# A change to a kernel

A Trainium2 kernel in Tile. Each change is traced through the code before it is run; then its result is given, and at the end why.

## The inputs

From the reference program:

~~~python
D_MODEL = 2048
BATCH = 1
SEQ = 256
DEPTH = 1
D_MIX = D_MODEL
D_POOL = D_MIX // 2
POOL_WINDOWS = (2, 4, 8, 16)
N_POOL_GROUPS = len(POOL_WINDOWS)
POOL_GROUP = D_POOL // N_POOL_GROUPS
D_ATTN = D_MIX - D_POOL
HEAD_DIM = 128
N_HEADS = D_ATTN // HEAD_DIM
IDX_HEADS = 16
IDX_DIM = 64
TOPK_MAX = 256
Q_BLOCK = 128
D_FF = 5632
CONV_WIDTH = 3
EPS = 1e-6
D_IN = D_POOL + 3 * D_ATTN + IDX_HEADS * IDX_DIM + IDX_DIM + IDX_HEADS
DEPTH_2 = 2
N_MIXERS = 2
N_FOX_LAYERS = (DEPTH_2 + 1) // 2
N_RET_LAYERS = DEPTH_2 // 2
FOX_HEAD_DIM = 128
FOX_HEADS = D_MODEL // FOX_HEAD_DIM
FOX_WIDTH = FOX_HEADS * FOX_HEAD_DIM
FOX_BLOCK = 128
FOX_IN_COLS = 4 * FOX_WIDTH + FOX_HEADS
RET_QK_DIM = 256
RET_HEADS = D_MODEL // RET_QK_DIM
RET_V_DIM = 2 * RET_QK_DIM
RET_QK_WIDTH = RET_HEADS * RET_QK_DIM
RET_V_WIDTH = RET_HEADS * RET_V_DIM
RET_CHUNK = 128
RET_IN_COLS = 2 * RET_QK_WIDTH + 2 * RET_V_WIDTH
ROPE_BASE = 10000.0
LN_EPS = 1e-5
GN_EPS = 1e-6
QK_EPS = 1e-6
def setup_inputs(seed=0):
    out = dict(first_inputs(seed))
    for name, value in second_inputs(seed + 1).items():
        if name != "x":
            out[name + "_2"] = value
    return out
def setup_inputs(seed=0):
    import zlib
    import numpy as np
    out = dict(_drawn_inputs(seed))
    spreads = {}
    factors = {'pool_scale': 4.675,
     'q_norm_g': 8.0,
     'k_norm_g': 8.0,
     'ffn_norm_g': 4.061,
     'conv_b': 8.0,
     'fox_b_f_2': 3.858,
     'fox_q_gain_2': 8.0,
     'fox_k_gain_2': 8.0}
    for name, (base, spread) in spreads.items():
        noise = np.random.default_rng([zlib.crc32(name.encode()), seed]).standard_normal(out[name].shape)
        drawn = base * np.exp(spread * noise) if base else spread * noise
        out[name] = jnp.asarray(drawn.astype(out[name].dtype))
    for name, factor in factors.items():
        out[name] = (out[name] * factor).astype(out[name].dtype)
    return out
~~~

## The kernel

This version passes the check below.

~~~python
import math
from contextlib import ExitStack, contextmanager
from collections import deque
from functools import partial
import numpy as np
import concourse.bass as bass
import concourse.tile as tile
from concourse import mybir
from concourse._compat import with_exitstack
from concourse.masks import make_identity
F32 = mybir.dt.float32
FR = mybir.dt.float32r
I32 = mybir.dt.int32
AF = mybir.ActivationFunctionType
OP = mybir.AluOpType
AX = mybir.AxisListType
P = 128
D = 2048
S = 256
DFF = 5632
NJ = DFF // P
EPS = 1e-6
LN_EPS = 1e-5
ALPHA = (2.0 * 2) ** 0.25
WINDOWS = (2, 4, 8, 16)
TOPK = 64
MASKED = -3.0e38
MARK = -3.3e38
BIG = 1.0e30
UE = 1024
SLOTS = 11
V = {}
def _columns():
    at = 0
    for name, n in (
        ("g_attn", 16), ("g_ffn", 16), ("pool_s", 8),
        ("gq1", 1), ("gk1", 1), ("gq2", 1), ("gk2", 1),
        ("cw", 3 * 2 * NJ), ("cb", 2 * NJ), ("bf", 16),
    ):
        V[name] = (at, n)
        at += n
    return at
NV = _columns()
C = {}
def _constants():
    at = 0
    for name, n in (("tri", 128), ("cm", 128), ("pen", 128), ("rcnt", 64), ("cos", 256), ("sin", 256)):
        C[name] = (at, n)
        at += n
    return at
NC_ = _constants()
@with_exitstack
def block(ctx: ExitStack, tc: tile.TileContext, a, out):
    nc = tc.nc
    mm = nc.tensor.matmul
    act = nc.scalar.activation
    v_ = nc.vector
    const = ctx.enter_context(tc.tile_pool(name="const", bufs=1))
    hp = ctx.enter_context(tc.tile_pool(name="hid", bufs=6))
    ap_ = ctx.enter_context(tc.tile_pool(name="acts", bufs=SLOTS))
    wp = ctx.enter_context(tc.tile_pool(name="wts", bufs=1))
    sp = ctx.enter_context(tc.tile_pool(name="small", bufs=2))
    accp = ctx.enter_context(tc.tile_pool(name="acc", bufs=4, space=bass.MemoryType.PSUM))
    trp = ctx.enter_context(tc.tile_pool(name="tr", bufs=2, space=bass.MemoryType.PSUM))
    atp = ctx.enter_context(tc.tile_pool(name="at", bufs=2, space=bass.MemoryType.PSUM))
    n_ = [0]
    def nm(s):
        n_[0] += 1
        return f"{s}_{n_[0]}"
    temps = []
    @contextmanager
    def part():
        with tc.tile_pool(name=nm("part"), bufs=2, reuse_waits="tile") as pool:
            temps.append(pool)
            yield
        temps.pop()
    def H(shape=(P, 2048), dt=F32):
        return hp.tile(list(shape), dt, tag="A", name=nm("H"))
    def A(shape=(P, 2048), dt=F32):
        return ap_.tile(list(shape), dt, tag="A", name=nm("A"))
    def T(shape, tag, bufs=2, dt=F32):
        return temps[-1].tile(list(shape), dt, tag=tag, bufs=bufs, name=nm(tag))
    def sm(shape, tag, bufs=2, dt=F32):
        return sp.tile(list(shape), dt, tag=tag, bufs=bufs, name=nm(tag))
    def acc():
        return accp.tile([P, 512], F32, tag="acc", name=nm("acc"))
    def tr():
        return trp.tile([P, 512], F32, tag="tr", name=nm("tr"))
    def at_():
        return atp.tile([P, 512], F32, tag="at", name=nm("at"))
    vec = const.tile([P, NV], F32, name="vec")
    nc.scalar.dma_start(vec, a["vecs"])
    ident = const.tile([P, P], F32, name="ident")
    make_identity(nc, ident)
    cst = const.tile([P, NC_], F32, name="cst")
    nc.scalar.dma_start(cst, a["consts"])
    ones = const.tile([P, P], F32, name="ones")
    nc.gpsimd.memset(ones, 1.0)
    def vc(name, i=0, n=1):
        o = V[name][0] + i
        return vec[:, o:o + n]
    def cc(name):
        o, n = C[name]
        return cst[:, o:o + n]
    def unit(src, slot=False):
        n = src.shape[-1]
        raw = wp.tile([P, n], F32, tag="raw", bufs=3, name=nm("raw"))
        nc.sync.dma_start(raw, src)
        if slot:
            w = A((P, 2, n), FR)
            h, l = w[:, 0], w[:, 1]
        else:
            h = wp.tile([P, n], FR, tag="wh", bufs=4, name=nm("wh"))
            l = wp.tile([P, n], FR, tag="wl", bufs=4, name=nm("wl"))
        nc.scalar.copy(h, raw)
        v_.tensor_sub(l, raw, h.bitcast(F32))
        return h, l
    beside = (deque(), deque())
    done = set()
    def add(name, gen, line=1):
        def run():
            yield from gen
            done.add(name)
        beside[line].append(run())
    def step():
        for q in beside:
            if q and next(q[0], done) is done:
                q.popleft()
    def need(*names):
        while not done.issuperset(names):
            assert any(beside)
            step()
    waiting = []
    def run_waiting(n=0):
        while len(waiting) > n:
            waiting.pop(0)()
    def gemm_w(src, k0, kt, evac, chunks, lag=0, extra=False, before=None):
        nk = 4 * len(kt)
        ku = UE // 512
        nu = nk // ku
        def job(c, u, t, h, l, ps):
            if u == 0:
                ps[t] = acc()
            for i in range(ku):
                k = u * ku + i
                xh = kt[k // 4][:, k % 4, 0, t * P:(t + 1) * P]
                xl = kt[k // 4][:, k % 4, 1, t * P:(t + 1) * P]
                hs, ls = h[:, i * 512:(i + 1) * 512], l[:, i * 512:(i + 1) * 512]
                mm(ps[t], xh, hs, start=k == 0, stop=False)
                mm(ps[t], xh, ls, start=False, stop=False)
                mm(ps[t], xl, hs, start=False, stop=k == nk - 1)
            if u == nu - 1:
                evac(c, t, ps[t])
        for c in chunks:
            ps = [None, None]
            for u in range(nu):
                if before is not None:
                    before(c, u)
                h, l = unit(src[k0 + c * nu + u], extra and u % 2 == 1)
                job(c, u, 0, h, l, ps)
                waiting.append(partial(job, c, u, 1, h, l, ps))
                run_waiting(lag)
                step()
    def both(f):
        held = {}
        def g(c, t, ps):
            held.setdefault(c, []).append(ps)
            if t:
                f(c, held.pop(c))
        return g
    def gemm_x(src, b, kt):
        return gemm_xs(src, [b], kt)[0]
    def gemm_xs(src, blocks, kt, before=None):
        ps = [acc() for _ in blocks]
        ku = UE // P
        nu = 16 // ku
        for u in range(nu):
            if before is not None and u == nu // 2:
                before()
            for b, p in zip(blocks, ps):
                h, l = unit(src[b * nu + u])
                for i in range(ku):
                    k = u * ku + i
                    x = kt[k // 4][:, k % 4]
                    xx = x.rearrange("p a t -> p (a t)")
                    if k == 15:
                        mm(p[:, 0:S], l[:, i * P:(i + 1) * P], x[:, 0], start=False, stop=False)
                    mm(p, h[:, i * P:(i + 1) * P], xx, start=k == 0, stop=k == 15)
                    if k < 15:
                        mm(p[:, 0:S], l[:, i * P:(i + 1) * P], x[:, 0], start=False, stop=False)
                step()
        return ps
    def join(ps, out_):
        b = T((P, S), "half", 2)
        nc.scalar.copy(b, ps[:, S:2 * S])
        v_.tensor_add(out_, ps[:, 0:S], b)
    def rsqrt(v, shape, eps, scale=None):
        n = shape[1]
        w = sm(shape, f"rs_w{n}")
        v_.tensor_scalar(w, v, scale if scale is not None else 1.0, eps, op0=OP.mult, op1=OP.add)
        y = sm(shape, f"rs_y{n}", dt=I32)
        v_.tensor_scalar(y, w.bitcast(I32), 1, None, op0=OP.logical_shift_right)
        v_.tensor_scalar(y, y, -1.0, float(0x5F3759DF), op0=OP.mult, op1=OP.add)
        r = y.bitcast(F32)
        for i in range(3):
            q = sm(shape, f"rs_q{n}")
            v_.tensor_mul(q, r, r)
            v_.scalar_tensor_tensor(q, q, 0.5 if i < 2 else -0.5, w, op0=OP.mult, op1=OP.mult)
            z = sm(shape, f"rs_r{n}", bufs=4)
            v_.scalar_tensor_tensor(z, q, -1.5 if i < 2 else 1.5, r, op0=OP.add, op1=OP.mult)
            r = z
        return r
    def split(dst, k, n, src):
        s = src.rearrange("p (k t) -> p k t", k=n)
        h, l = dst[:, k:k + n, 0, :], dst[:, k:k + n, 1, :]
        nc.scalar.copy(h, s)
        v_.tensor_sub(l, s, h.bitcast(F32))
    def transposed(src_t, c, ps, j):
        for t in range(2):
            nc.tensor.transpose(ps[:, j * S + t * P:j * S + (t + 1) * P], src_t[t][:, c * P:(c + 1) * P], ident)
    def transposed_k(src, ps):
        for t in range(2):
            nc.tensor.transpose(ps[:, t * P:(t + 1) * P], src[:, t * P:(t + 1) * P], ident)
    def mm3(out_, xh, xl, wh, wl, first=True, last=True):
        mm(out_, xh, wh, start=first, stop=False)
        mm(out_, xh, wl, start=False, stop=False)
        mm(out_, xl, wh, start=False, stop=last)
    def KT():
        return A((P, 4, 2, S), FR)
    def HT():
        return H((P, 4, 2, S), FR)
    ph = ExitStack()
    ph.enter_context(part())
    xt = [H() for _ in range(2)]
    hT = [HT() for _ in range(4)]
    xT = {}
    def first(c, u):
        if u == 7:
            tokens()
        i, j = divmod(u, 4)
        if j == 0:
            xT[i] = A((P, 8, S))
        src = xT[i][:, 2 * j:2 * j + 2]
        nc.sync.dma_start(src, a["xT"][:, 2 * u:2 * u + 2, :])
        for j in range(2):
            k = 2 * u + j
            g = vc("g_attn", k)
            hk = hT[k // 4][:, k % 4]
            act(hk[:, 0, :], src[:, j], AF.Copy, scale=g)
            v_.scalar_tensor_tensor(hk[:, 1, :], src[:, j], g, hk[:, 0, :].bitcast(F32), op0=OP.mult, op1=OP.subtract)
    r1 = sm((P, 2), "r1", 1)
    rb = const.tile([P, S], F32, name="rb")
    def broadcast(r, dst):
        ps = tr()
        for t in range(2):
            nc.tensor.transpose(ps[:, t * P:(t + 1) * P], r[:, t:t + 1].to_broadcast([P, P]), ident)
        nc.scalar.copy(dst, ps[:, :S])
    def factors(ss, r):
        s2 = sm((P, 2), "ssum")
        v_.tensor_reduce(s2, ss, axis=AX.X, op=OP.add)
        v_.tensor_copy(r, rsqrt(s2, (P, 2), EPS, 1.0 / D))
        broadcast(r, rb)
    def tokens():
        ss = sm((P, 2, 4), "ss")
        for t in range(2):
            nc.sync.dma_start(xt[t], a["x"][t * P:(t + 1) * P, :])
        for t in range(2):
            for i in range(4):
                junk = T((P, 512), "ps", 2)
                act(junk, xt[t][:, i * 512:(i + 1) * 512], AF.Square, accum_out=ss[:, t, i:i + 1])
        factors(ss, r1)
    v1 = {}
    def ev_v1(c, t, ps):
        if t == 0:
            v1[c] = A((P, 2, 2, 512), FR)
        act(v1[c][:, 0, t], ps, AF.Copy, scale=r1[:, t:t + 1])
        v_.scalar_tensor_tensor(v1[c][:, 1, t], ps, r1[:, t:t + 1], v1[c][:, 0, t].bitcast(F32), op0=OP.mult, op1=OP.subtract)
    gemm_w(a["w_v1"], 0, hT, ev_v1, [0], before=first)
    kw = T((P, S), "pu", 2)
    join(gemm_x(a["w_ix"], 0, hT), kw)
    v_.tensor_mul(kw, kw, rb)
    khl = T((P, 2, S), "pdd", 1, dt=FR)
    kh, kl = khl[:, 0], khl[:, 1]
    for e in range(2):
        rows = slice(64 * e, 64 * e + 64)
        nc.scalar.copy(kh[rows], kw[0:64])
        v_.tensor_sub(kl[rows], kw[0:64], kh[0:64].bitcast(F32))
    wx = sm((P, 2, 16), "wx", 1)
    r2 = sm((P, 2), "r2", 1)
    v_.tensor_scalar(r2, r1, 1.0 / 32.0, None, op0=OP.mult)
    ps = tr()
    transposed_k(kw, ps)
    for t in range(2):
        act(wx[:, t], ps[:, t * P + 64:t * P + 80], AF.Copy, scale=r2[:, t:t + 1])
    pen = T((P, 384), "pen1", 1)
    isc = T((P, 384), "pd", 1)
    def index_scores(b, qs):
        yield
        for e in range(2):
            h = 2 * b + e
            rows = slice(64 * e, 64 * e + 64)
            p = at_()
            for o, t, n in ((0, 0, P), (P, 1, S)):
                ts = slice(t * P, (t + 1) * P)
                mm(p[:, o:o + n], qs[e][:, ts], kh[:, 0:n], start=True, stop=False)
                mm(p[:, o:o + n], qs[e][rows, ts], kl[rows, 0:n], start=False, stop=True)
            rel = T((P, 384), "sm", 2)
            act(rel, p[:, :384], AF.Relu)
            for t, cols in ((0, slice(0, P)), (1, slice(P, 384))):
                w = wx[:, t, h:h + 1]
                if h == 0:
                    v_.tensor_scalar(isc[:, cols], rel[:, cols], w, None, op0=OP.mult)
                else:
                    v_.scalar_tensor_tensor(isc[:, cols], rel[:, cols], w, isc[:, cols], op0=OP.mult, op1=OP.add)
    for b in range(8):
        qx = T((P, S), "yf", 2)
        join(gemm_x(a["w_qx"], b, hT), qx)
        qs = []
        for e in range(2):
            rows, others = slice(64 * e, 64 * e + 64), slice(64 - 64 * e, 128 - 64 * e)
            q = T((P, S), "pT", 2, dt=FR)
            nc.scalar.copy(q[rows], qx[rows])
            v_.tensor_sub(q[others], qx[rows], q[rows].bitcast(F32))
            qs.append(q)
        add(("index", b), index_scores(b, qs))
    def choose():
        mneg = T((P, P), "half", 2)
        v_.tensor_scalar(mneg, cc("cm"), -MASKED, MASKED, op0=OP.mult, op1=OP.add)
        for cols, diag in ((slice(0, P), slice(0, P)), (slice(P, 384), slice(S, 384))):
            v_.tensor_mul(isc[:, diag], isc[:, diag], cc("cm"))
            v_.tensor_add(isc[:, diag], isc[:, diag], mneg)
            cur = isc[:, cols]
            for r in range(TOPK // 8):
                m8 = sm((P, 8), "m8", 4)
                v_.max(m8, cur)
                n = cols.stop - cols.start
                nxt = T((P, n), "ps", 2)
                v_.match_replace(nxt, m8, cur, MARK)
                cur = nxt
                if r % 2:
                    yield
            v_.tensor_scalar(pen[:, cols], cur, MARK, None, op0=OP.is_equal)
            v_.tensor_mul(pen[:, diag], pen[:, diag], cc("cm"))
        v_.tensor_scalar(pen, pen, -BIG, BIG, op0=OP.mult, op1=OP.add)
    add("choose", choose())
    def normed_stats(ps, tmp):
        for t in range(2):
            act(tmp[:, t], ps[t], AF.Square)
        s2 = sm((P, 8), "s2")
        v_.tensor_reduce(s2, tmp[:, 0:2].rearrange("p a (h d) -> p (a h) d", d=P), axis=AX.X, op=OP.add)
        return s2
    def factors_of(s2, scale, rin):
        c, eps = (1.0, EPS * P) if scale else (1.0 / P, EPS)
        if rin is None:
            return rsqrt(s2, (P, 8), eps, c)
        f = sm((P, 2), "rin2")
        v_.tensor_mul(f, rin, rin)
        m = sm((P, 8), "s2m")
        for t in range(2):
            v_.tensor_scalar(m[:, 4 * t:4 * t + 4], s2[:, 4 * t:4 * t + 4], f[:, t:t + 1], None, op0=OP.mult)
        r = rsqrt(m, (P, 8), eps, c)
        o = sm((P, 8), "s2o", 4)
        for t in range(2):
            v_.tensor_scalar(o[:, 4 * t:4 * t + 4], r[:, 4 * t:4 * t + 4], rin[:, t:t + 1], None, op0=OP.mult)
        return o
    def heads(src, gain, dst):
        yield
        for hp in range(2):
            p = tr()
            for j in range(2):
                transposed([src[:, 0], src[:, 1]], 2 * hp + j, p, j)
            h = dst[:, 0, 2 * hp:2 * hp + 2, :].rearrange("p h t -> p (h t)")
            l = dst[:, 1, 2 * hp:2 * hp + 2, :].rearrange("p h t -> p (h t)")
            act(h, p, AF.Copy, scale=gain)
            v_.scalar_tensor_tensor(l, p, gain, h.bitcast(F32), op0=OP.mult, op1=OP.subtract)
            yield
    def heads_q(name, ps, gain, dst, rin=None):
        tmp = A((P, 4, 512))
        for t in range(2):
            nc.scalar.copy(tmp[:, 2 + t], ps[t])
        r = factors_of(normed_stats(ps, tmp), True, rin)
        add(name, heads(tmp[:, 2:4], gain, dst))
        return r
    def heads_k(name, ps, gain, dst, rin=None):
        tmp = A((P, 4, 512))
        r = factors_of(normed_stats(ps, tmp), False, rin)
        kn = tmp[:, 2:4]
        for t in range(2):
            v_.tensor_tensor(kn[:, t].rearrange("p (h d) -> p h d", d=P), ps[t].rearrange("p (h d) -> p h d", d=P),
                             r[:, 4 * t:4 * t + 4].unsqueeze(2).to_broadcast([P, 4, P]), op=OP.mult)
        add(name, heads(kn, gain, dst))
    def scores(q, k, rq, penalty):
        p = at_()
        mm3(p[:, 0:P], q[0][:, 0:P], q[1][:, 0:P], k[0][:, 0:P], k[1][:, 0:P])
        mm3(p[:, P:384], q[0][:, P:S], q[1][:, P:S], k[0], k[1])
        s = T((P, 384), "sm", 2)
        mx = sm((P, 2), "mx", 4)
        sums = sm((P, 2), "sums", 4)
        pr = T((P, 384), "pr", 2)
        for t, cols in ((0, slice(0, P)), (1, slice(P, 384))):
            v_.scalar_tensor_tensor(s[:, cols], p[:, cols], rq[t], penalty[:, cols], op0=OP.mult, op1=OP.subtract)
            v_.tensor_reduce(mx[:, t:t + 1], s[:, cols], axis=AX.X, op=OP.max, negate=True)
            act(pr[:, cols], s[:, cols], AF.Exp, bias=mx[:, t:t + 1], accum_out=sums[:, t:t + 1])
        rs = sm((P, 2), "rsum", 4)
        v_.reciprocal(rs, sums)
        for t, cols in ((0, slice(0, P)), (1, slice(P, 384))):
            v_.tensor_scalar(pr[:, cols], pr[:, cols], rs[:, t:t + 1], None, op0=OP.mult)
        return pr
    def turned(pr):
        p = at_()
        for j in range(3):
            nc.tensor.transpose(p[:, j * P:(j + 1) * P], pr[:, j * P:(j + 1) * P], ident)
        pT = T((P, 2, 384), "pT", 2, dt=FR)
        nc.scalar.copy(pT[:, 0], p[:, :384])
        v_.tensor_sub(pT[:, 1], p[:, :384], pT[:, 0].bitcast(F32))
        return pT
    def values(pT, vv):
        o = at_()
        mm3(o[:, 0:S], vv(0, 0), vv(1, 0), pT[:, 0, 0:S], pT[:, 1, 0:S], last=False)
        mm3(o[:, P:S], vv(0, 1), vv(1, 1), pT[:, 0, S:384], pT[:, 1, S:384], first=False)
        return o[:, 0:S]
    def attention(qk, rq, vv, penalty, after, needs):
        while not done.issuperset(needs):
            yield
        pr = {}
        for i in range(5):
            if i < 4:
                q, k = ([x[:, j, i] for j in range(2)] for x in qk)
                pr[i] = scores(q, k, [rq[:, 4 * t + i:4 * t + i + 1] for t in range(2)], penalty(i))
            yield
            if i:
                pT = turned(pr.pop(i - 1))
                yield
                after(i - 1, values(pT, lambda j, s: vv[:, j, s, (i - 1) * P:i * P]))
            else:
                yield
    yT = [None, None, None, None]
    qk1 = {}
    rq1 = {}
    def ev_q1(c, ps):
        qk1["q", c] = A((P, 2, 4, S), FR)
        rq1[c] = heads_q(("q1", c), ps, vc("gq1"), qk1["q", c], r1)
    def ev_k1(c, ps):
        qk1["k", c] = A((P, 2, 4, S), FR)
        heads_k(("k1", c), ps, vc("gk1"), qk1["k", c], r1)
    def attn1(c):
        yT[2 + c] = KT()
        add(("attn1", c), attention((qk1["q", c], qk1["k", c]), rq1[c], v1[c], lambda i: pen,
                                    lambda i, o: split(yT[2 + c], i, 1, o),
                                    ["choose", ("q1", c), ("k1", c)]), 0)
    gemm_w(a["w_v1"], 0, hT, ev_v1, [1])
    for c in range(2):
        gemm_w(a["w_k1"], 0, hT, both(ev_k1), [c])
        gemm_w(a["w_q1"], 0, hT, both(ev_q1), [c])
        attn1(c)
    pw = [unit(a["pool_w"][i], True) for i in range(2048 // UE)]
    def pool_lhs(part, g, kc, db):
        o = (g * 2 + kc) * 256 + db * P
        u, i = divmod(o, UE)
        return pw[u][part][:, i:i + P]
    def pool_in(g, w):
        u = T((P, 2, S), "pu", 2)
        for i in range(2):
            join(gemm_x(a["w_u"], 2 * g + i, hT), u[:, i])
            v_.tensor_mul(u[:, i], u[:, i], rb)
        cur, step = u, 1
        while step < w:
            nxt = T((P, 2, S), "ps", 2)
            v_.tensor_copy(nxt[:, :, 0:step], cur[:, :, 0:step])
            v_.tensor_add(nxt[:, :, step:], cur[:, :, step:], cur[:, :, 0:S - step])
            cur, step = nxt, 2 * step
        d = T((P, 2, S), "pd", 1)
        v_.scalar_tensor_tensor(d, cur, 1.0 / w, u, op0=OP.mult, op1=OP.subtract)
        rc = cc("rcnt")[:, 16 * g:16 * g + w].unsqueeze(1).to_broadcast([P, 2, w])
        v_.tensor_tensor(d[:, :, 0:w], cur[:, :, 0:w], rc, op=OP.mult)
        v_.tensor_sub(d[:, :, 0:w], d[:, :, 0:w], u[:, :, 0:w])
        dd = T((P, 2, 2, S), "pdd", 1, dt=FR)
        split(dd, 0, 2, d.rearrange("p a t -> p (a t)"))
        return dd
    def pool_out(g, dd):
        for db in range(2):
            ps = acc()
            for kc in range(2):
                if kc == 1:
                    mm(ps[:, 0:S], pool_lhs(1, g, kc, db), dd[:, kc, 0], start=False, stop=False)
                mm(ps, pool_lhs(0, g, kc, db), dd[:, kc].rearrange("p a t -> p (a t)"), start=kc == 0, stop=kc == 1)
                if kc == 0:
                    mm(ps[:, 0:S], pool_lhs(1, g, kc, db), dd[:, kc, 0], start=False, stop=False)
            f = vc("pool_s", 2 * g + db)
            b = T((P, S), "half", 2)
            act(b, ps[:, S:], AF.Copy, scale=f)
            y = T((P, S), "yf", 2)
            v_.scalar_tensor_tensor(y, ps[:, 0:S], f, b, op0=OP.mult, op1=OP.add)
            split(yT[g // 2], 2 * (g % 2) + db, 1, y)
    yT[1], yT[0] = KT(), KT()
    dd = None
    for g in (3, 2, 1, 0):
        nxt = pool_in(g, WINDOWS[g])
        if g < 3:
            pool_out(g + 1, dd)
        dd = nxt
    ss2 = sm((P, 2, 4), "ss")
    rf = sm((P, 2), "r1", 1)
    hT = [HT() for _ in range(4)]
    def ev_out1(c, t, ps):
        xs = xt[t][:, c * 512:(c + 1) * 512]
        v_.tensor_add(xs, ps, xs)
        junk = T((P, 512), "ps", 2)
        act(junk, xs, AF.Square, accum_out=ss2[:, t, c:c + 1])
        if t:
            add(("h", c), hidden(c))
    def hidden(c):
        yield
        for j in range(4):
            k = 4 * c + j
            if j % 2 == 0:
                p = tr()
            transposed(xt, k, p, j % 2)
            o = p[:, (j % 2) * S:(j % 2 + 1) * S]
            g = vc("g_ffn", k)
            act(hT[c][:, j, 0, :], o, AF.Copy, scale=g)
            v_.scalar_tensor_tensor(hT[c][:, j, 1, :], o, g, hT[c][:, j, 0, :].bitcast(F32), op0=OP.mult, op1=OP.subtract)
        if c == 3:
            yield
            factors(ss2, rf)
    def ready1(c, u):
        if c == 0 and u == 3:
            pool_out(0, dd)
        if c == 0 and u == 6:
            need(("attn1", 1))
    need(("attn1", 0))
    gemm_w(a["w_out"], 0, [yT[2], yT[1], yT[0], yT[3]], ev_out1, range(4), before=ready1)
    ph.close()
    ph.enter_context(part())
    gT = [KT() for _ in range(NJ // 4)]
    def conv(ps, f):
        u = T((P, S), "cu", 2)
        join(ps, u)
        v_.tensor_mul(u, u, rb)
        c = T((P, S), "cc", 4)
        w = [vc("cw", j * 2 * NJ + f) for j in range(3)]
        v_.tensor_scalar(c, u, w[2], vc("cb", f), op0=OP.mult, op1=OP.add)
        v_.scalar_tensor_tensor(c[:, 1:], u[:, :S - 1], w[1], c[:, 1:], op0=OP.mult, op1=OP.add)
        v_.scalar_tensor_tensor(c[:, 2:], u[:, :S - 2], w[0], c[:, 2:], op0=OP.mult, op1=OP.add)
        return c
    ps = gemm_xs(a["w_up"], [0, 1], hT, before=lambda: need(("h", 3)))
    for j in range(NJ):
        gate = conv(ps[0], j)
        sg = T((P, S), "yf", 2)
        act(sg, gate, AF.Silu)
        val = conv(ps[1] if j == 0 else gemm_x(a["w_up"], 2 * j + 1, hT), NJ + j)
        v_.tensor_mul(val, sg, val)
        split(gT[j // 4], j % 4, 1, val)
        if j + 1 < NJ:
            ps = [gemm_x(a["w_up"], 2 * j + 2, hT)]
    hT = [HT() for _ in range(4)]
    def ev_down(c, t, ps):
        xs = xt[t][:, c * 512:(c + 1) * 512]
        v_.tensor_add(xs, ps, xs)
        if t:
            add(("x", c), hidden2(c))
    def hidden2(c):
        yield
        for j in range(0, 4, 2):
            p = tr()
            for i in range(2):
                transposed(xt, 4 * c + j + i, p, i)
            split(hT[c], j, 2, p)
    gemm_w(a["w_down"], 0, gT, ev_down, range(4))
    ph.close()
    ph.enter_context(part())
    v2 = {}
    def ev_v2(c, t, ps):
        if t == 0:
            v2[c] = A((P, 2, 2, 512), FR)
        nc.scalar.copy(v2[c][:, 0, t], ps)
        v_.tensor_sub(v2[c][:, 1, t], ps, v2[c][:, 0, t].bitcast(F32))
    need(("x", 2))
    gemm_w(a["w_v2"], 0, hT, ev_v2, [0], before=lambda c, u: need(("x", 3)) if u == 6 else None)
    fT = T((P, S), "yf", 2)
    join(gemm_x(a["w_f"], 0, hT), fT)
    cs = sm((P, 2, 16), "cs", 1)
    def forget():
        yield
        ps = tr()
        transposed_k(fT, ps)
        zf = sm((P, 2, 16), "zf", 1)
        for t in range(2):
            v_.tensor_add(zf[:, t], ps[:, t * P:t * P + 16], vc("bf", 0, 16))
        z = zf.rearrange("p a b -> p (a b)")
        ab = sm((P, 32), "fa", 1)
        v_.scalar_tensor_tensor(ab, z, -1.0, z, op0=OP.mult, op1=OP.max)
        ex = sm((P, 32), "fe", 1)
        act(ex, ab, AF.Exp, scale=-1.0)
        s1 = sm((P, 32), "fs", 1)
        v_.tensor_scalar(s1, ex, 2.0, None, op0=OP.add)
        v_.reciprocal(s1, s1)
        v_.tensor_mul(s1, s1, ex)
        sq_ = sm((P, 32), "fq2", 1)
        v_.tensor_mul(sq_, s1, s1)
        pl = sm((P, 32), "fp", 1)
        v_.tensor_scalar(pl, sq_, 1.0 / 15.0, None, op0=OP.mult)
        for d in (13.0, 11.0, 9.0, 7.0, 5.0, 3.0):
            v_.scalar_tensor_tensor(pl, pl, 1.0 / d, sq_, op0=OP.add, op1=OP.mult)
        v_.scalar_tensor_tensor(pl, pl, 1.0, s1, op0=OP.add, op1=OP.mult)
        lf = sm((P, 2, 16), "lf", 1)
        v_.tensor_scalar(lf.rearrange("p a b -> p (a b)"), z, 0.0, None, op0=OP.min)
        v_.scalar_tensor_tensor(lf.rearrange("p a b -> p (a b)"), pl, -2.0, lf.rearrange("p a b -> p (a b)"), op0=OP.mult, op1=OP.add)
        yield
        p = tr()
        mm(p[:, 0:16], cc("tri"), lf[:, 0], start=True, stop=True)
        mm(p[:, 16:32], ones, lf[:, 0], start=True, stop=False)
        mm(p[:, 16:32], cc("tri"), lf[:, 1], start=False, stop=True)
        nc.scalar.copy(cs.rearrange("p a b -> p (a b)"), p[:, :32])
    add("forget", forget())
    qk2 = {}
    rq2 = {}
    def ev_q2(c, ps):
        qk2["q", c] = A((P, 2, 4, S), FR)
        rq2[c] = heads_q(("q2", c), ps, vc("gq2"), qk2["q", c])
    def ev_k2(c, ps):
        qk2["k", c] = A((P, 2, 4, S), FR)
        heads_k(("k2", c), ps, vc("gk2"), qk2["k", c])
    def penalty2(h):
        p = at_()
        for t in range(2):
            nc.tensor.transpose(p[:, t * P:(t + 1) * P], cs[:, t, h:h + 1].to_broadcast([P, P]), ident)
        pe = T((P, 384), "pe", 2)
        v_.scalar_tensor_tensor(pe[:, 0:P], p[:, 0:P], cs[:, 0, h:h + 1], cc("pen"), op0=OP.subtract, op1=OP.add)
        v_.tensor_scalar(pe[:, P:S], p[:, 0:P], cs[:, 1, h:h + 1], None, op0=OP.subtract)
        v_.scalar_tensor_tensor(pe[:, S:384], p[:, P:S], cs[:, 1, h:h + 1], cc("pen"), op0=OP.subtract, op1=OP.add)
        return pe
    oT = {}
    def attn2(c):
        oT[c] = T((P, 4, S), "o2", 2)
        add(("attn2", c), attention((qk2["q", c], qk2["k", c]), rq2[c], v2[c], lambda i: penalty2(4 * c + i),
                                    lambda i, o: nc.scalar.copy(oT[c][:, i], o),
                                    ["forget", ("q2", c), ("k2", c)]), 0)
    yT = [None] * 4
    def gate2(c):
        g4 = T((P, 4, S), "g4", 1)
        for i in range(4):
            join(gemm_x(a["w_g2"], 4 * c + i, hT), g4[:, i])
        act(g4, g4, AF.Silu)
        yT[c] = KT()
        def gated():
            while ("attn2", c) not in done:
                yield
            v_.tensor_mul(oT[c], oT[c], g4)
            for i in range(0, 4, 2):
                split(yT[c], i, 2, oT[c][:, i:i + 2].rearrange("p a t -> p (a t)"))
        add(("y2", c), gated())
    gemm_w(a["w_v2"], 0, hT, ev_v2, range(1, 4))
    for c in range(4):
        gemm_w(a["w_k2"], 0, hT, both(ev_k2), [c])
        gemm_w(a["w_q2"], 0, hT, both(ev_q2), [c])
        attn2(c)
        if c:
            gate2(c - 1)
    gate2(3)
    LAG = 7
    def ev_ln(stt, then):
        def f(c, t, ps):
            xs = xt[t][:, c * 512:(c + 1) * 512]
            v_.scalar_tensor_tensor(xs, xs, ALPHA, ps, op0=OP.mult, op1=OP.add)
            v_.bn_stats(stt[:, t, c], xs)
            if c == 3:
                mv = sm((P, 2), "mv")
                v_.bn_aggr(mv, stt[:, t])
                then(t, mv[:, 0:1], rsqrt(mv[:, 1:2], (P, 1), LN_EPS))
        return f
    hT = [HT() for _ in range(4)]
    def ln0(t, mu, r):
        ts = slice(t * P, (t + 1) * P)
        for c in range(4):
            cols = slice(c * 512, (c + 1) * 512)
            xs = xt[t][:, cols]
            v_.scalar_tensor_tensor(xs, xs, mu, gb0[:, cols], op0=OP.subtract, op1=OP.mult)
            v_.scalar_tensor_tensor(xs, xs, r, bb0[:, cols], op0=OP.mult, op1=OP.add)
            p = tr()
            for j in range(4):
                js = slice(j * P, (j + 1) * P)
                nc.tensor.transpose(p[:, js], xs[:, js], ident)
            p = p.rearrange("p (k t) -> p k t", k=4)
            nc.scalar.copy(hT[c][:, :, 0, ts], p)
            v_.tensor_sub(hT[c][:, :, 1, ts], p, hT[c][:, :, 0, ts].bitcast(F32))
    st = sm((P, 2, 4, 6), "st")
    ev = ev_ln(st, ln0)
    need(("y2", 2))
    gemm_w(a["w_out2"], 0, yT, ev, range(3), before=lambda c, u: need(("y2", 3)) if c == 0 and u == 6 else None)
    ph.close()
    ph.enter_context(part())
    gb0, bb0 = T((P, D), "gb0", 1), T((P, D), "bb0", 1)
    nc.scalar.dma_start(gb0, a["ln"][0:1, :].to_broadcast([P, D]))
    nc.scalar.dma_start(bb0, a["ln"][2:3, :].to_broadcast([P, D]))
    gemm_w(a["w_out2"], 0, yT, ev, [3], lag=LAG, extra=True)
    v3 = {}
    def ev_v3(c, t, ps):
        if t == 0:
            v3[c] = A((P, 2, 2, 512), FR)
        nc.scalar.copy(v3[c][:, 0, t], ps)
        v_.tensor_sub(v3[c][:, 1, t], ps, v3[c][:, 0, t].bitcast(F32))
    gemm_w(a["w_v3"], 0, hT, ev_v3, [0], lag=LAG, extra=True)
    gemm_w(a["w_v3"], 0, hT, ev_v3, range(1, 8))
    ph.close()
    ph.enter_context(part())
    def rotary(b):
        o = T((P, 2, S), "rot", 2)
        tt = T((P, 2, S), "rt", 2)
        for i in range(2):
            join(gemm_x(a["w_qk3"], b + i, hT), tt[:, i])
        m = T((P, S), "rm", 2)
        v_.tensor_mul(o[:, 0], tt[:, 0], cc("cos"))
        v_.tensor_mul(m, tt[:, 1], cc("sin"))
        v_.tensor_sub(o[:, 0], o[:, 0], m)
        m = T((P, S), "rm", 2)
        v_.tensor_mul(o[:, 1], tt[:, 0], cc("sin"))
        v_.tensor_mul(m, tt[:, 1], cc("cos"))
        v_.tensor_add(o[:, 1], o[:, 1], m)
        r = T((P, 2, 2, S), "rhl", 2, dt=FR)
        nc.scalar.copy(r[:, 0], o)
        v_.tensor_sub(r[:, 1], o, r[:, 0].bitcast(F32))
        return r
    yT = [None] * 8
    ys = {}
    def retain(h, q, k, dec):
        yield
        yield
        p = at_()
        for i in range(2):
            mm3(p[:, 0:S], k[:, 0, i, 0:P], k[:, 1, i, 0:P], q[:, 0, i], q[:, 1, i], first=i == 0, last=i == 1)
        for i in range(2):
            mm3(p[:, S:384], k[:, 0, i, P:S], k[:, 1, i, P:S], q[:, 0, i, P:S], q[:, 1, i, P:S], first=i == 0, last=i == 1)
        w = T((P, 384), "pw3", 1)
        v_.tensor_mul(w, p[:, :384], dec)
        pt = T((P, 2, 384), "pT3", 2, dt=FR)
        nc.scalar.copy(pt[:, 0], w)
        v_.tensor_sub(pt[:, 1], w, pt[:, 0].bitcast(F32))
        yield
        yield
        vh = v3[h]
        o = [at_(), at_()]
        mm3(o[0], pt[:, 0, 0:P], pt[:, 1, 0:P], vh[:, 0, 0], vh[:, 1, 0])
        mm3(o[1], pt[:, 0, P:S], pt[:, 1, P:S], vh[:, 0, 0], vh[:, 1, 0], last=False)
        mm3(o[1], pt[:, 0, S:384], pt[:, 1, S:384], vh[:, 0, 1], vh[:, 1, 1], first=False)
        mv = sm((P, 2, 2), "mv")
        s6 = sm((P, 2, 6), "s6")
        for t in range(2):
            v_.bn_stats(s6[:, t], o[t])
            v_.bn_aggr(mv[:, t], s6[:, t])
        vr = sm((P, 2), "vr")
        v_.tensor_copy(vr, mv[:, :, 1])
        r = rsqrt(vr, (P, 2), EPS)
        ys[h] = A((P, 4, 512))
        for t in range(2):
            v_.tensor_scalar(ys[h][:, t], o[t], mv[:, t, 0:1], r[:, t:t + 1], op0=OP.subtract, op1=OP.mult)
    def ev_g3(h, t, ps):
        if t == 0:
            need(("retain", h))
        y, sg = ys[h][:, t], ys[h][:, 2 + t]
        act(sg, ps, AF.Silu)
        v_.tensor_mul(y, y, sg)
        if t:
            yT[h] = KT()
            add(("y3", h), turn3(h))
    def turn3(h):
        y = ys.pop(h)
        yield
        for j in range(0, 4, 2):
            p = tr()
            for i in range(2):
                transposed([y[:, 0], y[:, 1]], j + i, p, i)
            split(yT[h], j, 2, p)
            yield
    for h in range(8):
        dec = T((P, 384), "dec", 2)
        nc.scalar.dma_start(dec, a["decay"][h])
        q = rotary(4 * h)
        k = rotary(4 * h + 2)
        add(("retain", h), retain(h, q, k, dec))
        gemm_w(a["w_g3"], 0, hT, ev_g3, [h])
    gb, bb = H(), H()
    nc.scalar.dma_start(gb, a["ln"][1:2, :].to_broadcast([P, D]))
    nc.scalar.dma_start(bb, a["ln"][3:4, :].to_broadcast([P, D]))
    def ln1(t, mu, r):
        for c in range(4):
            cols = slice(c * 512, (c + 1) * 512)
            xs = xt[t][:, cols]
            v_.scalar_tensor_tensor(xs, xs, mu, gb[:, cols], op0=OP.subtract, op1=OP.mult)
            v_.scalar_tensor_tensor(xs, xs, r, bb[:, cols], op0=OP.mult, op1=OP.add)
            nc.sync.dma_start(out[t * P:(t + 1) * P, cols], xs)
    st = sm((P, 2, 4, 6), "st")
    ev = ev_ln(st, ln1)
    need(("y3", 6))
    gemm_w(a["w_out3"], 0, yT, ev, range(3), before=lambda c, u: need(("y3", 7)) if c == 0 and u == 14 else None)
    gemm_w(a["w_out3"], 0, yT, ev, [3], lag=LAG, extra=True)
    run_waiting()
    ph.close()
def _w(w, ku=UE // 512):
    k, n = w.shape
    return np.ascontiguousarray(
        w.reshape(k // (P * ku), ku, P, n // 512, 512).transpose(3, 0, 2, 1, 4).reshape(-1, P, ku * 512)
    )
def _x(w, ku=UE // P):
    k, n = w.shape
    return np.ascontiguousarray(
        w.reshape(k // (P * ku), ku, P, n // P, P).transpose(3, 0, 2, 1, 4).reshape(-1, P, ku * P)
    )
def _pad(w):
    return np.concatenate([w, np.zeros((w.shape[0], P - w.shape[1]), w.dtype)], axis=1)
def _col(v):
    return v.reshape(-1, P).T
def _tables():
    f = np.float32
    i = np.arange(P)
    cst = np.zeros((P, NC_), f)
    def put(name, x):
        o, n = C[name]
        cst[:, o:o + n] = x
    put("tri", (i[:, None] <= i[None, :]).astype(f))
    put("cm", (i[None, :] <= i[:, None]).astype(f))
    put("pen", np.where(i[None, :] <= i[:, None], 0.0, BIG).astype(f))
    rc = np.ones((4, 16), f)
    for g, w in enumerate(WINDOWS):
        rc[g] = 1.0 / np.minimum(np.arange(16) + 1, w).astype(f)
    put("rcnt", np.broadcast_to(rc.reshape(1, 64), (P, 64)))
    inv = np.power(f(10000.0), -np.arange(0, 256, 2, dtype=f) / f(256.0)).astype(f)
    ang = (np.arange(S, dtype=f)[None, :] * inv[:, None]).astype(f)
    put("cos", np.cos(ang))
    put("sin", np.sin(ang))
    lg = np.log1p(-np.exp2(-5.0 - np.arange(8, dtype=np.float64)))
    t = np.arange(S)
    dt = t[None, :] - i[:, None]
    d0 = np.where(dt >= 0, np.exp(np.maximum(dt, 0)[None] * lg[:, None, None]), 0.0)
    dec = np.concatenate([d0, d0[:, :, :P]], axis=2) / 16.0
    return cst, dec.astype(f)
_OUT = ("out_dram", (S, D))
def kernel(**inputs):
    import concourse.bacc as _bacc
    import concourse.tile as _tile
    from concourse.bass_utils import run_bass_kernel_spmd as _run
    g = {k: np.asarray(v) for k, v in inputs.items()}
    w_in = g["w_in"]
    arrays = {"x": np.ascontiguousarray(g["x"].reshape(S, D))}
    arrays["xT"] = np.ascontiguousarray(arrays["x"].T.reshape(16, P, S).transpose(1, 0, 2))
    arrays["w_u"] = _x(w_in[:, 0:1024])
    arrays["w_q1"] = _w(w_in[:, 1024:2048])
    arrays["w_k1"] = _w(w_in[:, 2048:3072])
    arrays["w_v1"] = _w(w_in[:, 3072:4096])
    arrays["w_qx"] = _x(w_in[:, 4096:5120])
    arrays["w_ix"] = _x(_pad(w_in[:, 5120:5200]))
    pw = g["pool_w"].reshape(4, 2, P, 256).transpose(2, 0, 1, 3).reshape(P, 2048)
    arrays["pool_w"] = np.ascontiguousarray(pw.reshape(P, 2048 // UE, UE).transpose(1, 0, 2))
    w_out = g["w_out"]
    arrays["w_out"] = _w(np.concatenate([w_out[1024:1536], w_out[512:1024], w_out[:512], w_out[1536:]], axis=0))
    up = g["w_up"].reshape(D, 2, NJ, P).transpose(0, 2, 1, 3).reshape(D, 2 * DFF)
    arrays["w_up"] = _x(up)
    arrays["w_down"] = _w(g["w_down"])
    fox = g["fox_w_in_2"][0]
    arrays["w_q2"] = _w(fox[:, 0:2048])
    arrays["w_k2"] = _w(fox[:, 2048:4096])
    arrays["w_v2"] = _w(fox[:, 4096:6144])
    arrays["w_g2"] = _x(fox[:, 6144:8192])
    arrays["w_f"] = _x(_pad(fox[:, 8192:8208]))
    arrays["w_out2"] = _w(g["fox_w_out_2"][0])
    ret = g["ret_w_in_2"][0]
    qk = np.stack([ret[:, 0:2048].reshape(D, 8, 256), ret[:, 2048:4096].reshape(D, 8, 256)], axis=2)
    arrays["w_qk3"] = _x(qk.reshape(D, 4096))
    arrays["w_v3"] = _w(ret[:, 4096:8192])
    arrays["w_g3"] = _w(ret[:, 8192:12288])
    arrays["w_out3"] = _w(g["ret_w_out_2"][0])
    vec = np.zeros((P, NV), np.float32)
    def put(name, x):
        o, n = V[name]
        vec[:, o:o + n] = x
    put("g_attn", _col(g["attn_norm_g"]))
    put("g_ffn", _col(g["ffn_norm_g"]))
    put("pool_s", _col(g["pool_scale"]))
    put("gq1", g["q_norm_g"].reshape(P, 1))
    put("gk1", g["k_norm_g"].reshape(P, 1))
    put("gq2", g["fox_q_gain_2"].reshape(P, 1))
    put("gk2", g["fox_k_gain_2"].reshape(P, 1))
    put("cw", np.concatenate([_col(g["conv_w"][j]) for j in range(3)], axis=1))
    put("cb", _col(g["conv_b"]))
    put("bf", np.broadcast_to(g["fox_b_f_2"].reshape(1, 16), (P, 16)))
    arrays["vecs"] = vec
    arrays["ln"] = np.ascontiguousarray(np.concatenate([g["ln_gain_2"], g["ln_bias_2"]], axis=0))
    arrays["consts"], arrays["decay"] = _tables()
    nc = _bacc.Bacc("TRN2", target_bir_lowering=False, num_devices=1, dynamic_dma_scratch_size=1024)
    ins, feeds = {}, {}
    for name, x in arrays.items():
        feeds[f"in_{name}"] = x
        ins[name] = nc.dram_tensor(f"in_{name}", x.shape, F32, kind="ExternalInput").ap()
    out = nc.dram_tensor(_OUT[0], _OUT[1], F32, kind="ExternalOutput").ap()
    with _tile.TileContext(nc) as tc:
        block(tc, ins, out)
    r = _run(nc, [feeds], core_ids=[0])
    return r.results[0][_OUT[0]].reshape(1, S, D)
~~~

## The check

Each version is built for the chip and then run in the instruction-level simulator with its race detector on. The run must end, and the outputs must be finite and agree with the reference within bounds. A version can fail by a data race, a semaphore race, a deadlock, NaN or inf, wrong values, a read of memory that it has not written, or a refusal by the build. The simulator fills memory that was never written with NaN and refuses most reads of bytes that still belong to an earlier tile. Tile gives a tile its slot at its first write; tiles of one tag take their slots in the order in which the code first writes them, while other ready work may be reordered; a deadlock over slots is found when the kernel is built.

## Change 1, to the kernel above

~~~diff
--- before.py
+++ after.py
@@ -102,12 +102,12 @@
     def cc(name):
         o, n = C[name]
         return cst[:, o:o + n]
-    def unit(src, slot=False):
+    def unit(src, slot=None):
         n = src.shape[-1]
         raw = wp.tile([P, n], F32, tag="raw", bufs=3, name=nm("raw"))
         nc.sync.dma_start(raw, src)
         if slot:
-            w = A((P, 2, n), FR)
+            w = slot((P, 2, n), dt=FR)
             h, l = w[:, 0], w[:, 1]
         else:
             h = wp.tile([P, n], FR, tag="wh", bufs=4, name=nm("wh"))
@@ -134,7 +134,7 @@
     def run_waiting(n=0):
         while len(waiting) > n:
             waiting.pop(0)()
-    def gemm_w(src, k0, kt, evac, chunks, lag=0, extra=False, before=None):
+    def gemm_w(src, k0, kt, evac, chunks, lag=0, extra=None, before=None):
         nk = 4 * len(kt)
         ku = UE // 512
         nu = nk // ku
@@ -156,7 +156,7 @@
             for u in range(nu):
                 if before is not None:
                     before(c, u)
-                h, l = unit(src[k0 + c * nu + u], extra and u % 2 == 1)
+                h, l = unit(src[k0 + c * nu + u], extra if u % 2 else None)
                 job(c, u, 0, h, l, ps)
                 waiting.append(partial(job, c, u, 1, h, l, ps))
                 run_waiting(lag)
@@ -453,7 +453,7 @@
         gemm_w(a["w_k1"], 0, hT, both(ev_k1), [c])
         gemm_w(a["w_q1"], 0, hT, both(ev_q1), [c])
         attn1(c)
-    pw = [unit(a["pool_w"][i], True) for i in range(2048 // UE)]
+    pw = [unit(a["pool_w"][i], A) for i in range(2048 // UE)]
     def pool_lhs(part, g, kc, db):
         o = (g * 2 + kc) * 256 + db * P
         u, i = divmod(o, UE)
@@ -693,14 +693,14 @@
     gb0, bb0 = T((P, D), "gb0", 1), T((P, D), "bb0", 1)
     nc.scalar.dma_start(gb0, a["ln"][0:1, :].to_broadcast([P, D]))
     nc.scalar.dma_start(bb0, a["ln"][2:3, :].to_broadcast([P, D]))
-    gemm_w(a["w_out2"], 0, yT, ev, [3], lag=LAG, extra=True)
+    gemm_w(a["w_out2"], 0, yT, ev, [3], lag=LAG, extra=A)
     v3 = {}
     def ev_v3(c, t, ps):
         if t == 0:
             v3[c] = A((P, 2, 2, 512), FR)
         nc.scalar.copy(v3[c][:, 0, t], ps)
         v_.tensor_sub(v3[c][:, 1, t], ps, v3[c][:, 0, t].bitcast(F32))
-    gemm_w(a["w_v3"], 0, hT, ev_v3, [0], lag=LAG, extra=True)
+    gemm_w(a["w_v3"], 0, hT, ev_v3, [0], lag=LAG, extra=A)
     gemm_w(a["w_v3"], 0, hT, ev_v3, range(1, 8))
     ph.close()
     ph.enter_context(part())
@@ -793,7 +793,9 @@
     ev = ev_ln(st, ln1)
     need(("y3", 6))
     gemm_w(a["w_out3"], 0, yT, ev, range(3), before=lambda c, u: need(("y3", 7)) if c == 0 and u == 14 else None)
-    gemm_w(a["w_out3"], 0, yT, ev, [3], lag=LAG, extra=True)
+    ph.close()
+    ph.enter_context(part())
+    gemm_w(a["w_out3"], 0, yT, ev, [3], lag=LAG - 1, extra=partial(T, tag="unit", bufs=4))
     run_waiting()
     ph.close()
 def _w(w, ku=UE // 512):
@@ -892,7 +894,8 @@
         feeds[f"in_{name}"] = x
         ins[name] = nc.dram_tensor(f"in_{name}", x.shape, F32, kind="ExternalInput").ap()
     out = nc.dram_tensor(_OUT[0], _OUT[1], F32, kind="ExternalOutput").ap()
-    with _tile.TileContext(nc) as tc:
-        block(tc, ins, out)
+    with _tile.TileContext(nc, schedule_with_timeline_sim=True) as tc:
+        with tc.manual_schedule(engines={mybir.EngineType.PE}):
+            block(tc, ins, out)
     r = _run(nc, [feeds], core_ids=[0])
     return r.results[0][_OUT[0]].reshape(1, S, D)
~~~

### Trace

1. Hunks in order.
 - `unit`: `slot` becomes a callable, `w = slot((P, 2, n), dt=FR)`.
 - `gemm_w`: `extra=None`, and each unit passes `extra if u % 2 else None`.
 - `pw`: passes `A`, the "acts" pool.
 - `w_out2` chunk 3 and `w_v3` chunk 0: `extra=A`.
 - `w_out3` chunk 3: the part is closed and a new one opened, `lag=LAG - 1`, and odd units go to tag "unit", 4 buffers of (P,2,1024) float32r.
 - `TileContext`: `schedule_with_timeline_sim=True`, and `block` runs inside `manual_schedule` for the PE.

2. The callables. `A(shape=(P, 2048), dt=F32)` accepts `((P, 2, n), dt=FR)`. `partial(T, tag="unit", bufs=4)` leaves shape positional and `dt` by name, so it matches `T(shape, tag, bufs=2, dt=F32)`. `T` reads `temps[-1]` at call time, after the new `part()` has appended its pool. The tile has the same shape and dtype as before, with `h, l = w[:, 0], w[:, 1]` written by ACT and DVE before any matmul reads them. These names close.

3. Which odd and even units are live in the last GEMM? Here `kt` has 8 entries, so nk=32, ku=2, nu=16. With lag 6, u=0 uses wh/wl and leaves job 0 waiting, and u=1 uses "unit". At u=7 the waiting jobs are 1 to 6, so with the new one the odd units are 1, 3, 5, 7: four. At u=8 the even ones are 2, 4, 6, 8: four. At u=15 the odd ones are 9, 11, 13, 15. Four slots of "unit" and four of wh/wl suffice in code order. Unit 9 replaces unit 1, whose second job was emitted in iteration 7. The tail is emitted by `run_waiting()` before the second `ph.close()`.

4. Does a PE held to code order stall on the "acts" slots elsewhere, taking the hold to mean code order? In the old last GEMM, eight `yT` plus four odd units would be 12 against `SLOTS = 11`; the new tag takes those four away. For `w_out2` chunk 3: four `yT` and four odd units make 8; the first `v3` comes after the last reads of `yT`. Retention: at head 0, eight `v3` plus `ys[0]` make 9; later a finished `v3` is replaced by a `yT`, and with two `ys` the count stays at or below 11. Part one before `pw`: `attn1(0)` needs eleven `next` calls once its needs are met. They are met three steps into the `w_k1` chunk 1 loop, leaving 5 + 8 = 13 steps, so k0, q0 and `v1[0]` have had their last reads by then.

5. Tags with one buffer: `pool_in(g)` writes the new "pdd" before `pool_out(g + 1, dd)` reads the old one. The blocked first write is `nc.scalar.copy` in `split`, on ACT, which is not in the manual set. The PE order is the `gemm_x` of `pool_in`, then the `pool_out` matmuls. Those need the old `dd`, `pw` and a free `acc`; the banks are emptied by `join`, emitted before that `split`. The PE itself is never behind the blocked write. For "pT" in the index loop, the two steps of the next `gemm_x` complete `index_scores(b)` before new `q` tiles are written. No cycle is visible in the printed code.

6. PSUM: `acc` has 4 banks. At `pool_out(0, dd)` two are held by the GEMM and two are used. In the lagged hand-over from `w_out2` to `w_v3`, at most one plus one are held. `at` and `tr` tiles are drained before a third is needed; in `retain`, `p` is last read by the `tensor_mul` before `o` is written. Eight banks in all, unchanged.

7. Space, in bytes per partition. The new part holds only "unit": 4 × 2 × 1024 × 4 = 32768. The closed retention part held rot 4096, rt 4096, rm 2048, half 2048, rhl 8192, pw3 1536, pT3 6144, dec 3072: 31232. The largest part before was the first: ps 4096, pu 4096, pdd 4096, half 2048, pen1 1536, pd 2048, sm 3072, yf 2048, pT 6144, pr 3072: 32256. The new part therefore raises the peak by 512, and the fixed pools need adding up.

8. Fixed pools. NV = 16+16+8+4+264+88+16 = 412, so `vec` is 1648, padded to 1664 at 32 bytes; `ident` 512, `cst` 960×4 = 3840, `ones` 512, `rb` 1024: 7552. "hid" 6×8192 = 49152. "acts" 11×8192 = 90112. "wts" 3×4096 + 4×4096 + 4×4096 = 45056. Sum 191872.

9. "small", each tile padded to 32 bytes: three `rsqrt` widths, ten tiles each: 960. r1 32, ssum 64, ss 64, wx 128, r2 32, m8 128, s2 64, rin2 64, s2m 64, s2o 128, mx, sums and rsum 384. cs, zf, fa, fe, fs, fq2, fp and lf 1024. st 2×192 = 384, mv 64, s6 2×64 = 128, vr 64. Total 3776. Fixed sum 195648.

10. Against the limit. The Trainium skill's page on SBUF gives 224 KiB active per partition on trn2, less the DMA-descriptor scratch. Here `dynamic_dma_scratch_size=1024` shrinks the scratch; read as bytes per partition, 229376 − 1024 = 228352 remain. The old peak was 195648 + 32256 = 227904, which fits with 448 spare. The new one is 195648 + 32768 = 228416, which is 64 over. Any small builder constants would add to that. If tiles were not padded, the small `rsqrt` tiles alone would return over 500 bytes and it would fit; likewise if the scratch were not taken from this range.

11. Could the new pool share with "hid" or "acts"? Both were entered on `ctx` and stay open to the end. Only the part's pool is closed, so "unit" can use only the room above the fixed pools.

12. Weighing. Names, lag, PSUM and PE order close on the printed lines. The space sum exceeds the derived limit by 64 bytes, which is met at build time, before any schedule matters. The margin rests on the 32-byte padding and on how the scratch is deducted, so the forecast is a refusal for space with moderate confidence; a slot deadlock from the fixed PE order comes second.

Verdict before the run: the build refuses it (chance of passing: 42 in 100).

### Result

The version was refused by the build.

~~~text
ValueError: Not enough space for pool "part_3934" with 32 kb per partition, max_allocated=0 in MemoryType.SB. There was 31.78125 kb per partition left
  Pool allocated at kernel.py:73
  line 899, in kernel: block(tc, ins, out)
~~~

## Trying a fix

Steps 7 and 10 found it. The message's 32 kb is "unit", 32768 bytes; 31.78125 kb is 32544, so 224 are missing, not 64. `ones` holds 512 bytes throughout, but only `forget` reads it. Moving it into that part preserves the four buffers and the lag.

~~~diff
--- before.py
+++ after.py
@@ -95,6 +95,4 @@
     cst = const.tile([P, NC_], F32, name="cst")
     nc.scalar.dma_start(cst, a["consts"])
-    ones = const.tile([P, P], F32, name="ones")
-    nc.gpsimd.memset(ones, 1.0)
     def vc(name, i=0, n=1):
         o = V[name][0] + i
@@ -581,4 +579,6 @@
     join(gemm_x(a["w_f"], 0, hT), fT)
     cs = sm((P, 2, 16), "cs", 1)
+    ones = T((P, P), "ones", 1)
+    nc.gpsimd.memset(ones, 1.0)
     def forget():
         yield
~~~

Every part now has 33056 bytes; "unit" takes 32768 and leaves 288. The forget part had half 2048, yf 2048, sm 3072, pr 3072, pT 6144, pe 3072, o2 8192 and g4 4096; with `ones` it is 32256, which fits. `forget` finishes before that part closes. The main risk is that the refusal hid a slot deadlock or scheduling fault under the fixed PE order, which the trace found none of. Chance of passing: 77 in 100.

The patched version passed the check.

The run confirms that the last pool now fits and that no slot deadlock lay behind the refusal; the patched version was not run on a chip. The patch cures the fault and keeps the four "unit" buffers, `lag=LAG - 1` and the held PE order. It gives up only the early, permanent `ones`: the memset now sits after the first `w_v2` chunk and `w_f`. The code shows no other place that needs mending.

## Why change 1 failed

An SBUF pool must fit in what the open pools leave, and a closed pool returns only its own bytes. The refusal applies this rule: the new pool asks for 32 kb where 31.78125 kb are left. The Trainium skill's page on SBUF gives the active size and the scratch deduction. Before the change the odd units of the last GEMM took slots of "acts", which was already counted, and the retention part asked for only 31232 bytes.

On a chip. The build refuses this version, so no program exists and nothing reaches a chip.

The trace in hindsight. The forecast was right, and by the true cause. Steps 7 to 10 decided it: the new part's bytes against the room above the fixed pools.

Step 10 is false in two figures. "64 over" is 224 by the message, and "448 spare" is 288 (32544 − 32256). The derived room, 32704, is 160 bytes too large; the printed code does not show what holds those bytes, and step 10 allowed for "small builder constants". The part and pool sums of steps 7 to 9 recount correctly.

The refusal settles the doubts of step 10 over padding and scratch: neither frees enough room. Steps 4 and 5 take the PE hold to mean code order. The pass of the patched version agrees with their finding of no deadlock, but does not prove that reading of the hold.

To carry over. When a change opens a new SBUF pool beside pools that stay open, add up the bytes of every open pool plus the new one, and compare the new pool with the largest one that already fitted in that place. When part of the builder's own use is unknown, a few hundred bytes to spare in such a sum do not settle that the pool fits, since the unknown part can only take room away: here it took 160 bytes, and the patched version fits with 288 bytes to spare.
